# A change to a kernel

A Trainium2 kernel in raw Bass. Each change is traced through the code before it is run; then its result is given, and at the end why.

## The inputs

From the reference program:

~~~python
D_MODEL = 1024
BATCH = 1
SEQ = 512
DEPTH = 1
HEAD_DIM = 64
NSA_HEADS = 8
NSA_KV = 2
NSA_REP = NSA_HEADS // NSA_KV
RWKV_HEADS = 8
NSA_WIDTH = NSA_HEADS * HEAD_DIM
RWKV_WIDTH = RWKV_HEADS * HEAD_DIM
MIX_WIDTH = NSA_WIDTH + RWKV_WIDTH
KV_WIDTH = NSA_KV * HEAD_DIM
ROPE_DIM = HEAD_DIM // 4
ROPE_THETA = 500000.0
CMP_BLOCK = 32
CMP_STRIDE = 16
CMP_HIDDEN = 256
SEL_BLOCK = 64
SEL_TOPK = 8
WINDOW = 512
Q_BLOCK = 128
DECAY_RANK = 64
ICLR_RANK = 64
RWKV_SHIFT_WIDTH = 3 * RWKV_WIDTH + DECAY_RANK + ICLR_RANK
IN_SIZES = (NSA_WIDTH, KV_WIDTH, KV_WIDTH, KV_WIDTH, KV_WIDTH, KV_WIDTH, KV_WIDTH,
            3 * NSA_HEADS, NSA_WIDTH, RWKV_SHIFT_WIDTH, RWKV_WIDTH)
IN_WIDTH = sum(IN_SIZES)
SCALE = HEAD_DIM ** -0.5
RMS_EPS = 1e-6
GN_EPS = 64e-5
NEG_INF = -1e30
FORCE_BONUS = 1e3
DEPTH_2 = 2
CHUNK = 64
N_MIXERS = 2
MEM_LEN = 256
MEM_WIDTH = D_MODEL // 4
MEM_HEADS = 4
MEM_HEAD_DIM = MEM_WIDTH // MEM_HEADS
TOKEN_WIDTH = D_MODEL - MEM_WIDTH
GLA_HEADS = 4
def setup_inputs(seed=0):
    out = dict(first_inputs(seed))
    for name, value in second_inputs(seed + 1).items():
        if name != "x":
            out[name + "_2"] = value
    return out
def setup_inputs(seed=0):
    import zlib
    import numpy as np
    out = dict(_drawn_inputs(seed))
    spreads = {}
    factors = {'cmp_pos_k': 8.0,
     'decay_up': 8.0,
     'k_k': 3.784,
     'gn_b': 2.672,
     'mem_norm_2': 8.0,
     'gla_gate_b_2': 3.416,
     'gla_out_norm_2': 13.524,
     'mem_qk_norm_2': 8.0,
     'conv_b_2': 2.84}
    for name, (base, spread) in spreads.items():
        noise = np.random.default_rng([zlib.crc32(name.encode()), seed]).standard_normal(out[name].shape)
        drawn = base * np.exp(spread * noise) if base else spread * noise
        out[name] = __import__('jax').numpy.asarray(drawn.astype(out[name].dtype))
    for name, factor in factors.items():
        out[name] = (out[name] * factor).astype(out[name].dtype)
    return out
~~~

## The kernel

This version passes the check below. Parts that the changes do not touch are left out, as marked.

~~~python
import math
from contextlib import ExitStack
from dataclasses import dataclass
import numpy as np
import concourse.bass as bass
from concourse import mybir
F32 = mybir.dt.float32
F32R = mybir.dt.float32r
ACT = mybir.ActivationFunctionType
ALU = mybir.AluOpType
AX = mybir.AxisListType
P = 128
# ... lines 13 to 27 left out
CH = 64
NCH = T // CH
# ... lines 30 to 34 left out
GH, GK, GV = 4, 96, 192
# ... lines 36 to 81 left out
    for what in plan:
# ... lines 83 to 87 left out
    for what in plan:
# ... lines 89 to 132 left out
def product(nc, acc, left, right, first, last):
    nc.tensor.matmul(acc, lhsT=left[0], rhs=right[0], start=first, stop=False)
    nc.tensor.matmul(acc, lhsT=left[0], rhs=right[1], start=False, stop=False)
    return nc.tensor.matmul(acc, lhsT=left[1], rhs=right[0], start=False, stop=last)
class Gained:
# ... lines 138 to 153 left out
    def scalar(self, act):
# ... lines 155 to 157 left out
        for j in range(KD):
# ... lines 159 to 162 left out
            nc.scalar.activation(self.hi[:, j, :], self.x[:, j, :], ACT.Copy, scale=self.gain[:, j:j + 1]
# ... lines 164 to 174 left out
        if self.col is not None:
            act.wait_ge(self.s_ct, self.cols + 1)
            nc.scalar.activation(self.col[:, :], self.col_bank, ACT.Copy).then_inc(self.s_col, 1)
# ... lines 178 to 307 left out
        mm = product(self.nc, self.banks[half][b][:, :], self.ring.outputs(self.n0 + pos, kk % 2, b), self.src(self.order[kk]),
                     kk == 0, kk == KD - 1)
# ... lines 310 to 388 left out
class FeedForward:
# ... lines 390 to 492 left out
    def scalar(self, act):
# ... lines 494 to 496 left out
        for j in range(FT):
# ... lines 498 to 512 left out
            nc.scalar.activation(self.m_hi[:, j, :], self.m[:, :], ACT.Copy).then_inc(self.s_mh, 1)
# ... lines 514 to 536 left out
class LayerOneMemory:
    def __init__(self, nc, c):
# ... lines 539 to 547 left out
        self.kv = at("k", r + 2048 * RT_WA, "kv", [P, 4, NCH, CH])
# ... lines 549 to 562 left out
        self.en, self.vtok = at("f", x + 8192, "en", [P, 4, T]), at("n", x + 8192, "vtok", [P, 4, NCH, CH])
        s = Shelf(nc, "l1c", x + 16384)
        self.amx, self.ars, self.g_end = s.sb("amx", [P, 64]), s.sb("ars", [P, 64]), s.sb("gend", [P, 4, NCH])
        self.last = at("s", s.at, "last", [P, CH])
        self.mean, self.var = s.sb("mean", [P, 32]), s.sb("var", [P, 32])
        self.abk = at("b", b, "abk", [P, 4, 4, NCH, CH])
        self.w1 = at("n", b + 16384, "w1", [P, CMP_B // 2, CMP_H])
        s = Shelf(nc, "l1a", a)
        self.av = at("a", a, "av", [P, 4, NCH, CH])
# ... lines 572 to 574 left out
        self.mb = at("a", s.at, "mb", [P, 2, NCH, CH])
        self.s, self.s1, self.tmp = s.sb("s", [P, 2, 4, CH]), s.sb("s1", [P, 4, CH]), s.sb("tmp", [P, 4, CH])
        self.gt, self.gates = s.sb("gt", [24, T]), s.sb("gates", [P, TT, 24])
        self.mask_add, self.mask = s.sb("maskadd", [P, TT, 32]), s.sb("mask", [P, TT, 32])
# ... lines 579 to 582 left out
        self.g = at("g", s.at, "g", [P, 2, NCH, CH])
# ... lines 584 to 587 left out
        self.z, self.y = at("z", a + 36864, "z", [P, 4, NCH, CH]), at("y", a + 36864, "y", [P, 4, NCH, CH])
    def kr(self, rows, i, cs):
        return self.rt[rows, i:i + 5:4, cs]
class Sparse:
# ... lines 592 to 601 left out
    def __init__(self, nc, k, m, banks, hi, lo, projected, values):
# ... lines 603 to 608 left out
        (self.s_sw, self.s_t1, self.s_t2, self.s_rot, self.s_gs, self.s_gt, self.s_gate, self.s_xp, self.s_h, self.s_plain, self.s_ht, self.s_hid,
         self.s_kv, self.s_kc, self.s_zero, self.s_cs, self.s_d, self.s_mx, self.s_e, self.s_n, self.s_tr, self.s_pt, self.s_co,
         self.s_o) = sems(nc, "nsa", "sw", "t1", "t2", "rot", "gs", "gt", "gate", "xp", "h", "plain", "ht", "hid", "kv", "kc", "zero", "cs",
# ... lines 612 to 616 left out
    def begin(self, sp):
# ... lines 618 to 624 left out
        for kv, t0 in ((0, CT_KC), (1, CT_VC)):
            sp.dma_start(m.other[0:64, kv, :], m.ct[64:128, t0, :]).then_inc(self.i_other[kv], 16)
            sp.dma_start(m.other[64:128, kv, :], m.ct[0:64, t0, :]).then_inc(self.i_other[kv], 16)
# ... lines 628 to 633 left out
        sp.dma_start(m.mask[:, :, :], k["cmp_mask"]).then_inc(self.i_mm, 16)
    def load(self, sp, kv, i):
        c = slice(4 * i, 4 * i + 4)
        sp.dma_start(self.m.w1[:, c, :], self.k["w1v" if kv else "w1k"][:, c, :]).then_inc(self.i_w1[i], 16)
    def sync(self, sp):
        for what, n, i in self.order:
# ... lines 640 to 645 left out
        for what, n, i in self.order:
# ... lines 647 to 662 left out
        for what, n, i in self.order:
# ... lines 664 to 743 left out
    def hidden(self, pe, kv, i):
        m = self.m
        if i == 0:
            pe.wait_ge(self.s_xp, 4 * kv + 4)
        pe.wait_ge(self.i_w1[i], 16 * kv + 16)
        for j in range(4 * i, 4 * i + 4):
            mm = self.nc.tensor.matmul(self.b[kv][0:2 * CMP_N, 0:CMP_H], lhsT=m.xp[:, kv, :, :, j].rearrange("p g c -> p (g c)"),
# ... lines 751 to 786 left out
    def scalar(self, act):
        nc, m, b, N = self.nc, self.m, self.b, 64
        for what, n, i in self.order:
# ... lines 790 to 793 left out
            if what == "plain":
                act.wait_ge(self.s_h, 4 * n + 4)
                nc.scalar.activation(m.plain[:, n, :], b[n][0:2 * CMP_N, 0:CMP_H], ACT.Copy).then_inc(self.s_plain, 1)
# ... lines 797 to 803 left out
            if what == "unit":
                u = n - 2
                if 0 <= u < N:
# ... lines 807 to 810 left out
                    nc.scalar.activation(m.apt[:, u % 2, 0:w], b[2][:, 0:w], ACT.Copy).then_inc(self.s_apt, 1)
# ... lines 812 to 818 left out
            if what == "turn":
                act.wait_ge(self.s_tr, n + 1)
                nc.scalar.activation(m.pt[:, 4 * n:4 * n + 4, :], self.b[2 + n][:, :].rearrange("p (h q) -> p h q", h=4), ACT.Copy
                                     ).then_inc(self.s_pt, 1)
            if what == "mix":
# ... lines 824 to 826 left out
                nc.scalar.activation(self.hi[:, n, :], m.ct[:, CT_GN + n, :], ACT.Copy).then_inc(self.s_mhi, 1)
            yield
    def vector(self, dve):
        for what, n, i in self.order:
# ... lines 831 to 849 left out
            if what == "scores":
                self.masked(dve, n)
# ... lines 852 to 884 left out
    def inputs(self, dve, kv):
        m = self.m
        if kv == 0:
            dve.wait_ge(self.i_pos, 16)
            dve.wait_ge(self.s_rot, 2)
        for cross in range(2):
            if cross:
                dve.wait_ge(self.i_other[kv], 32)
            for half, rows in enumerate(HALVES):
                g = 1 - half if cross else half
                src = m.other[rows, kv, :] if cross else m.ct[rows, CT_KC + kv, :]
                ap = bass.AP(tensor=src.tensor, offset=src.offset + half, ap=[src.ap[0], [CMP_S, CMP_N], [2, CMP_B // 2]])
                self.nc.vector.tensor_tensor(
                    m.xp[rows, kv, g, :, :], ap, m.pos[rows, kv, :].unsqueeze(1).broadcast_to([64, CMP_N, CMP_B // 2]),
                    ALU.add).then_inc(self.s_xp, 1)
    def masked(self, dve, half):
        nc, m, C = self.nc, self.m, CMP_N
        if half == 0:
            dve.wait_ge(self.i_ma, 16)
            dve.wait_ge(self.i_mm, 16)
        dve.wait_ge(self.s_cs, 1)
        c = slice(16 * half, 16 * half + 16)
        s3 = m.sc[:, c, 0:C]
        nc.vector.tensor_tensor(s3.rearrange("p (h t) c -> p h t c", h=4),
                                self.b[half][:, :].rearrange("p (h t c) -> p h t c", h=4, t=TT)[:, :, :, 0:C],
                                m.mask_add[:, :, 0:C].unsqueeze(1).broadcast_to([P, 4, TT, C]), ALU.add).then_inc(self.s_d, 1)
        dve.wait_ge(self.s_d, 2 * half + 1)
        nc.vector.tensor_reduce(m.mx[:, c], s3, AX.X, ALU.max).then_inc(self.s_mx, 1)
        dve.wait_ge(self.s_mx, half + 1)
        nc.vector.tensor_tensor(s3, s3, m.mx[:, c].unsqueeze(2).broadcast_to([P, 16, C]), ALU.subtract).then_inc(self.s_d, 1)
    def softmax(self, dve):
# ... lines 916 to 921 left out
        nc.vector.tensor_tensor(s4, s4, m.mask[:, :, 0:C].unsqueeze(1).broadcast_to([P, 8, TT, C]), ALU.mult
# ... lines 923 to 956 left out
class Recurrent:
# ... lines 958 to 966 left out
    for n in range(26):
        order += [("level", n, 0)] + [("merge", n - 1, 0)] * (5 <= n <= 24)
    order += [("pre", n, 0) for n in range(8)] + [("gain", i, 0) for i in range(4)]
    for c in range(NCH):
        order += [("as", c, 0), ("u", c, 0), ("ds", c, 0), ("y", c, 0)]
    tail = len(order)
    order += [("mean", 0, 0), ("var", 0, 0)]
    last = len(order)
    order += [("out", i, 0) for i in range(4)]
    n = len(order)
    mixed = [RT_WA] + [RT_K + i for i in range(4)] + [RT_R + i for i in range(4)] + [RT_V + i for i in range(4)]
    levels = 6
    def __init__(self, nc, k, m, col, banks, hi, lo, sparse, s_in, projected):
        self.nc, self.k, self.m, self.col, self.b, self.hi, self.lo, self.sparse = nc, k, m, col, banks, hi, lo, sparse
        self.s_in, self.projected = s_in, projected
        self.i_lora, self.i_w0, self.i_ds, self.i_sm, self.i_la = sems(nc, "rf", "ilora", "iw0", "ids", "ism", "ila")
        (self.s_d, self.s_mix, self.s_th, self.s_w, self.s_sw, self.s_a, self.s_aa, self.s_sq, self.s_ss, self.s_max, self.s_ln,
         self.s_en, self.s_key, self.s_rk, self.s_g, self.s_eg, self.s_bs, self.s_fin) = sems(
            nc, "rf", "d", "mix", "th", "w", "sw", "a", "aa", "sq", "ss", "max", "ln", "en", "key", "rk", "g", "eg",
            "bs", "fin")
        (self.s_t, self.s_tc, self.s_p, self.s_pc, self.s_mb, self.s_lg, self.s_gc, self.s_dd, self.s_z, self.s_wv,
         self.s_dz) = sems(nc, "rc", "t", "tc", "p", "pc", "mb", "g", "gc", "dd", "z", "w", "dz")
        (self.s_pre, self.s_prec, self.s_as, self.s_rhs, self.s_pu, self.s_u, self.s_ds, self.s_s1, self.s_tmp, self.s_st,
         self.s_y, self.s_yc) = sems(nc, "rs", "pre", "prec", "as", "rhs", "pu", "u", "ds", "s1", "tmp", "st", "y", "yc")
        (self.s_sg, self.s_gb, self.s_gw, self.s_mean, self.s_cen, self.s_q, self.s_var, self.s_l, self.s_r, self.s_sc, self.s_ot,
         self.s_yn, self.s_m, self.s_mhi, self.s_mlo) = sems(nc, "ro", "sg", "gb", "gw", "mean", "cen", "q", "var", "l", "r",
                                                             "sc", "t", "yn", "m", "mhi", "mlo")
    def begin(self, sp):
        m, k = self.m, self.k
        sp.dma_start(m.lora[:, :], k["lora"]).then_inc(self.i_lora, 16)
        sp.dma_start(m.w0[:, :], k["w0"]).then_inc(self.i_w0, 16)
        sp.dma_start(m.dsum[:, :], k["decay_sum"]).then_inc(self.i_ds, 16)
    def sync(self, sp):
        for what, n, i in self.order:
            if what == "turn" and n == 0:
                sp.wait_ge(self.s_a, 4)
                sp.wait_ge(self.s_w, 4)
                sp.dma_start(self.m.small[:, :, :], self.k["small"]).then_inc(self.i_sm, 16)
                sp.dma_start(self.m.last[:, :], self.k["last"]).then_inc(self.i_la, 16)
            yield
# ... lines 1007 to 1012 stand in the diff
                                             ALU.subtract).then_inc(self.s_mlo, 1)
            yield
    def tensor(self, pe):
        nc, m, k, b = self.nc, self.m, self.k, self.b
        wa = m.rt[:, RT_WA, :]
        for what, n, i in self.order:
            if what == "decays":
                if n == 0:
                    pe.wait_ge(self.i_lora, 16)
                    pe.wait_ge(self.i_w0, 16)
                    pe.wait_ge(self.s_th, 1)
                if n >= 2:
                    pe.wait_ge(self.s_sw, n - 1)
                nc.tensor.matmul(b[n % 2][:, :], lhsT=wa[0:64, n * P:n * P + P], rhs=m.lora[0:64, :], start=True, stop=False)
                nc.tensor.matmul(b[n % 2][:, :], lhsT=k["ones"][0:1, :], rhs=m.w0[:, :], start=False, stop=True
                                 ).then_inc(self.s_w, 1)
            if what == "rates":
                if n >= 2:
                    pe.wait_ge(self.s_aa, n - 1)
                nc.tensor.matmul(b[2 + n % 2][:, :], lhsT=m.lora[64:128, n * P:n * P + P], rhs=wa[64:128, :],
                                 start=True, stop=True).then_inc(self.s_a, 1)
            if what == "squares":
                pe.wait_ge(self.s_sq, n + 1)
                if n < 2:
                    pe.wait_ge(self.s_sw, 4)
                else:
                    pe.wait_ge(self.s_max, n - 1)
                nc.tensor.matmul(b[n % 2][:, :], lhsT=k["heads"][:, :], rhs=m.eg[:, n, :], start=True, stop=True
                                 ).then_inc(self.s_ss, 1)
            if what == "decay":
                if n == 0:
                    pe.wait_ge(self.i_ds, 16)
                    pe.wait_ge(self.s_aa, 4)
                if n >= 2:
                    pe.wait_ge(self.s_eg, 2 * n - 2)
                for t in range(TT):
                    mm = nc.tensor.matmul(b[2 + n % 2][:, t * P:t * P + P], lhsT=m.sw[:, t, n * P:n * P + P], rhs=m.dsum[:, :],
                                          start=True, stop=True)
                mm.then_inc(self.s_g, 1)
# ... lines 1052 to 1062 left out
            if what == "level":
                if n < 4 * self.levels:
# ... lines 1065 to 1069 left out
            if what == "as":
                pe.wait_ge(self.s_st, n + 1)
# ... lines 1072 to 1085 left out
            if what == "ds":
                pe.wait_ge(self.s_u, n + 1)
                if n:
                    pe.wait_ge(self.s_tmp, n)
# ... lines 1090 to 1094 left out
            if what == "y":
                if n:
                    pe.wait_ge(self.s_yc, n)
                for j in range(4):
                    out = slice(CH * j, CH * j + CH)
                    for rows in HALVES:
                        nc.tensor.matmul(b[3][rows, out], lhsT=m.abk[rows, 3, j, n, :], rhs=m.vtok[rows, j, n, :],
                                         start=True, stop=False)
                    for rows in HALVES:
                        nc.tensor.matmul(b[3][rows, out], lhsT=m.abk[rows, 1, j, n, :], rhs=m.u[rows, n % 2, j, :],
                                         start=False, stop=False)
                    for rows in HALVES:
                        mm = nc.tensor.matmul(b[3][rows, out], lhsT=m.rt[rows, RT_R + j, n * CH:n * CH + CH],
                                              rhs=m.s[rows, n % 2, j, :], start=False, stop=True)
                mm.then_inc(self.s_y, 1)
            if what == "out":
                pe.wait_ge(self.s_sc, n + 1)
                for c in range(NCH):
                    for rows in HALVES:
                        mm = nc.tensor.matmul(b[n][rows, CH * c:CH * c + CH], lhsT=m.y[rows, n, c, :],
                                              rhs=k["ident"][rows, rows], start=True, stop=True)
                mm.then_inc(self.s_ot, 1)
            yield
    def turn(self, pe, n):
        m, i = self.m, n % 4
        src = m.rt[:, (RT_V, RT_B, RT_K)[n // 4] + i, :]
        if n == 0:
            pe.wait_ge(self.s_fin, 4)
        if n >= 2:
            pe.wait_ge(self.s_tc, n - 1)
        for c in range(NCH):
            for rows in HALVES:
                mm = self.nc.tensor.matmul(self.b[n % 2][rows, CH * c:CH * c + CH], lhsT=src[rows, c * CH:c * CH + CH],
                                           rhs=self.k["ident"][rows, rows], start=True, stop=True)
        mm.then_inc(self.s_t, 1)
    def pair(self, pe, n):
        m = self.m
        which, i, c0 = n // 8, n // 2 % 4, 4 * (n % 2)
        src = m.rt[:, (RT_B if which == 0 else RT_K) + i, :]
        if n >= 2:
            pe.wait_ge(self.s_pc, n - 1)
        for c in range(4):
            cs = slice((c0 + c) * CH, (c0 + c + 1) * CH)
            for rows in HALVES:
                mm = self.nc.tensor.matmul(
                    self.b[2 + n % 2][rows, 2 * CH * c:2 * CH * c + 2 * CH].rearrange("p (a t) -> p a t", a=2),
                    lhsT=src[rows, cs], rhs=m.kr(rows, i, cs), start=True, stop=True)
# ... lines 1142 to 1165 stand in the diff
                                               rhs=m.g[rows, n % 2, c, :], start=True, stop=True)
            mm.then_inc(self.s_dz, 1)
        pe.wait_ge(self.s_wv, n)
        for c in range(NCH):
            for rows in HALVES:
                mm = self.nc.tensor.matmul(self.b[3][rows, CH * c:CH * c + CH], lhsT=m.g[rows, n % 2, c, :],
                                           rhs=m.w[rows, i, c, :], start=True, stop=True)
        mm.then_inc(self.s_dd, 1)
    def pre(self, pe, n):
        m, which, i = self.m, n // 4, n % 4
        if n == 0:
            pe.wait_ge(self.s_wv, 24)
        if n >= 2:
            pe.wait_ge(self.s_prec, n - 1)
        for c in range(NCH):
            for rows in HALVES:
                left = m.abk[rows, 2, i, c, :] if which == 0 else m.ktok[rows, i, c, :]
                mm = self.nc.tensor.matmul(self.b[n % 2][rows, CH * c:CH * c + CH], lhsT=left, rhs=m.vtok[rows, i, c, :],
                                           start=True, stop=True)
        mm.then_inc(self.s_pre, 1)
    def scalar(self, act):
        nc, m, b, col = self.nc, self.m, self.b, self.col
        for what, n, i in self.order:
            if what == "low":
                act.wait_ge(self.s_mix, 1)
                nc.scalar.activation(m.rt[0:64, RT_WA, :], m.rt[0:64, RT_WA, :], ACT.Tanh).then_inc(self.s_th, 1)
            if what == "decays":
                act.wait_ge(self.s_w, n + 1)
                nc.scalar.activation(m.sw[:, n, :], b[n % 2][:, :], ACT.Sigmoid).then_inc(self.s_sw, 1)
            if what == "rates":
                act.wait_ge(self.s_a, n + 1)
                nc.scalar.activation(m.aa[:, n, :], b[2 + n % 2][:, :], ACT.Sigmoid, bias=col["a0"][:, n:n + 1]
                                     ).then_inc(self.s_aa, 1)
            if what == "squares":
                act.wait_ge(self.s_mix, n + 2)
                nc.scalar.activation(m.eg[:, n, :], m.rt[:, RT_K + n, :], ACT.Square, scale=col["k_k"][:, n:n + 1]
                                     ).then_inc(self.s_sq, 1)
            if what == "root":
                act.wait_ge(self.s_max, 4)
                nc.scalar.activation(m.eg[:, :, :], m.eg[:, :, :], ACT.Ln, scale=2.0 ** 32).then_inc(self.s_ln, 1)
                act.wait_ge(self.s_ln, 1)
                nc.scalar.activation(m.en[:, :, :], m.eg[:, :, :], ACT.Exp, scale=-0.5, bias=self.k["eps"][:, 2:3]
                                     ).then_inc(self.s_en, 1)
            if what == "decay":
                act.wait_ge(self.s_g, n + 1)
                act.wait_ge(self.s_rk, n + 1)
                nc.scalar.activation(m.eg[:, n, :], b[2 + n % 2][:, :], ACT.Exp).then_inc(self.s_eg, 1)
                nc.scalar.activation(m.en[:, n, :], b[2 + n % 2][:, :], ACT.Exp, scale=-1.0).then_inc(self.s_eg, 1)
            if what == "turn":
                out = (m.vtok, m.btok, m.ktok)[n // 4]
                if n == 0:
                    act.wait_ge(self.s_fin, 4)
                act.wait_ge(self.s_t, n + 1)
                nc.scalar.activation(out[:, n % 4, :, :], b[n % 2][:, :].rearrange("p (c t) -> p c t", t=CH), ACT.Copy
                                     ).then_inc(self.s_tc, 1)
            if what == "level" and n < 4 * self.levels:
# ... lines 1222 to 1228 stand in the diff
                if n >= 2:
                    act.wait_ge(self.s_y, n - 1)
                nc.scalar.activation(m.u[:, n % 2, :, :], b[1][:, 0:4 * CH].rearrange("p (i t) -> p i t", t=CH), ACT.Copy
                                     ).then_inc(self.s_u, 1)
            if what == "gate":
                act.wait_ge(*self.projected)
                nc.scalar.activation(m.ct[:, CT_G:CT_G + 4, :], m.ct[:, CT_G:CT_G + 4, :], ACT.Silu).then_inc(self.s_sg, 1)
            if what == "gain":
                act.wait_ge(self.s_gb, n + 1)
                nc.scalar.activation(m.ct[:, CT_G + n, :], m.ct[:, CT_G + n, :], ACT.Copy, scale=col["gn_w"][:, n:n + 1]
                                     ).then_inc(self.s_gw, 1)
            if what == "y":
                act.wait_ge(self.s_y, n + 1)
                nc.scalar.activation(m.y[:, :, n, :], b[3][:, 0:4 * CH].rearrange("p (i t) -> p i t", t=CH), ACT.Copy
                                     ).then_inc(self.s_yc, 1)
                if n >= 2:
                    self.square(act, n - 2)
            if what == "mean":
                self.square(act, NCH - 2)
                self.square(act, NCH - 1)
            if what == "var":
                act.wait_ge(self.s_var, NCH)
                nc.scalar.activation(m.var[:, :], m.var[:, :], ACT.Ln, scale=1.0 / HD, bias=self.k["eps"][:, 1:2]
                                     ).then_inc(self.s_l, 1)
                act.wait_ge(self.s_l, 1)
                nc.scalar.activation(m.var[:, :], m.var[:, :], ACT.Exp, scale=-0.5).then_inc(self.s_r, 1)
            if what == "out":
                act.wait_ge(self.s_m, n + 1)
                nc.scalar.activation(self.hi[:, 4 + n, :], m.ct[:, CT_G + n, :], ACT.Copy).then_inc(self.s_mhi, 1)
            yield
    def square(self, act, c):
        m = self.m
        act.wait_ge(self.s_cen, c + 1)
        if c >= 2:
            act.wait_ge(self.s_var, c - 1)
        self.nc.scalar.activation(m.ysq[:, c % 2, :, :], m.y[:, :, c, :], ACT.Square).then_inc(self.s_q, 1)
    def shift(self, dve, n):
        nc, m, j = self.nc, self.m, self.mixed[n]
        p, d = m.rt[:, j, :], m.mixd[:, n % 2, :]
        if n >= 2:
            dve.wait_ge(self.s_mix, n - 1)
        dve.wait_ge(self.s_in, n + 1)
        nc.vector.tensor_tensor(d[:, 1:T], p[:, 0:T - 1], p[:, 1:T], ALU.subtract)
        nc.vector.tensor_scalar(d[:, 0:1], p[:, 0:1], -1.0, None, ALU.mult).then_inc(self.s_d, 1)
        dve.wait_ge(self.s_d, n + 1)
        nc.vector.scalar_tensor_tensor(out=p, in0=d, scalar=self.col["mu"][:, j - RT_R:j - RT_R + 1], in1=p, op0=ALU.mult, op1=ALU.add
                                       ).then_inc(self.s_mix, 1)
    def vector(self, dve):
        nc, m, b = self.nc, self.m, self.b
        for what, n, i in self.order:
            if what == "low":
                self.shift(dve, 0)
            if what == "decays":
                self.shift(dve, 1 + n)
            if what == "rates":
                self.shift(dve, 5 + n)
            if what == "squares":
                self.shift(dve, 9 + n)
                dve.wait_ge(self.s_ss, n + 1)
                nc.vector.tensor_scalar(m.eg[:, n, :], b[n % 2][:, :], 1e-24, None, ALU.max).then_inc(self.s_max, 1)
            if what == "key":
                self.key(dve, n)
            if what == "decay":
                self.decay(dve, n)
            if what == "pair":
                which, j, c0 = n // 8, n // 2 % 4, 4 * (n % 2)
                if n == 0:
                    dve.wait_ge(self.i_sm, 16)
                    dve.wait_ge(self.i_la, 16)
                    dve.wait_ge(*self.projected)
                if n == 8:
                    dve.wait_ge(self.sparse.s_h, 8)
                dve.wait_ge(self.s_p, n + 1)
                dst = m.abk[:, 2 * which:2 * which + 2, j, c0:c0 + 4, :].rearrange("p a c t -> p c a t")
                nc.vector.tensor_tensor(dst, b[2 + n % 2][:, :].rearrange("p (c a t) -> p c a t", c=4, a=2),
                                        m.small[:, 0:2, :].unsqueeze(1).broadcast_to([P, 4, 2, CH]), ALU.mult
                                        ).then_inc(self.s_pc, 1)
# ... lines 1306 to 1316 stand in the diff
                if n == 0:
                    dve.wait_ge(self.sparse.s_co, 4)
                dve.wait_ge(self.s_pre, n + 1)
                nc.vector.tensor_copy((m.av if n < 4 else m.kv)[:, n % 4, :, :],
                                      b[n % 2][:, :].rearrange("p (c t) -> p c t", t=CH)).then_inc(self.s_prec, 1)
                if n == 7:
# ... lines 1323 to 1330 stand in the diff
            if what == "ds" and n < NCH - 1:
                dve.wait_ge(self.s_s1, n + 1)
                dve.wait_ge(self.s_ds, n + 1)
                nc.vector.tensor_tensor(m.tmp[:, :, :], b[2][:, 0:4 * CH].rearrange("p (i t) -> p i t", t=CH), m.s1[:, :, :],
                                        ALU.add).then_inc(self.s_tmp, 1)
# ... lines 1336 to 1341 stand in the diff
                if n == 0:
                    dve.wait_ge(self.s_sg, 1)
                g = m.bonus[:, n, :]
                nc.vector.scalar_tensor_tensor(out=g, in0=g, scalar=self.col["gn_b"][:, n:n + 1], in1=m.ct[:, CT_G + n, :],
                                               op0=ALU.add, op1=ALU.mult).then_inc(self.s_gb, 1)
            if what == "y":
                if n >= 1:
                    self.centre(dve, n - 1)
                if n >= 3:
                    self.variance(dve, n - 3)
            if what == "mean":
                self.centre(dve, NCH - 1)
                for c in (NCH - 3, NCH - 2):
                    self.variance(dve, c)
            if what == "var":
                self.variance(dve, NCH - 1)
            if what == "out":
                yn, g = m.yn[:, n, :], m.ct[:, CT_G + n, :]
                if n == 0:
                    dve.wait_ge(self.s_r, 1)
                    self.scale(dve, 0)
                if n < 3:
                    self.scale(dve, n + 1)
                dve.wait_ge(self.s_ot, n + 1)
                dve.wait_ge(self.s_gw, 4)
                nc.vector.tensor_tensor(yn, b[n][:, :], g, ALU.mult).then_inc(self.s_yn, 1)
                dve.wait_ge(self.s_yn, n + 1)
                nc.vector.tensor_tensor(g, yn, m.bonus[:, n, :], ALU.add).then_inc(self.s_m, 1)
            yield
    def centre(self, dve, c):
        nc, m = self.nc, self.m
        y, mean = m.y[:, :, c, :], m.mean[:, 4 * c:4 * c + 4]
        dve.wait_ge(self.s_yc, c + 1)
        nc.vector.tensor_reduce(mean, y, AX.X, ALU.add).then_inc(self.s_mean, 1)
        dve.wait_ge(self.s_mean, c + 1)
        nc.vector.scalar_tensor_tensor(out=y, in0=mean.unsqueeze(2).broadcast_to([P, 4, CH]), scalar=-1.0 / HD, in1=y,
                                       op0=ALU.mult, op1=ALU.add).then_inc(self.s_cen, 1)
    def variance(self, dve, c):
        dve.wait_ge(self.s_q, c + 1)
        self.nc.vector.tensor_reduce(self.m.var[:, 4 * c:4 * c + 4], self.m.ysq[:, c % 2, :, :], AX.X, ALU.add
                                     ).then_inc(self.s_var, 1)
    def scale(self, dve, i):
        y = self.m.y[:, i, :, :]
        self.nc.vector.tensor_tensor(y, y, self.m.var[:, i:i + 29:4].unsqueeze(2).broadcast_to([P, NCH, CH]), ALU.mult
                                     ).then_inc(self.s_sc, 1)
    def key(self, dve, j):
        nc, m, col = self.nc, self.m, self.col
        r, kk, key = m.rt[:, RT_R + j, :], m.rt[:, RT_KK + j, :], m.rt[:, RT_K + j, :]
        tmp = m.mixd[:, j % 2, :]
        if j == 0:
            dve.wait_ge(self.s_mix, 13)
            dve.wait_ge(self.s_en, 1)
            dve.wait_ge(self.s_aa, 4)
        nc.vector.scalar_tensor_tensor(out=kk, in0=key, scalar=col["k_k"][:, j:j + 1], in1=m.en[:, j, :], op0=ALU.mult,
                                       op1=ALU.mult).then_inc(self.s_key, 1)
        nc.vector.tensor_scalar(tmp, m.aa[:, j, :], -1.0, col["k_a"][:, j:j + 1], ALU.add, ALU.mult).then_inc(self.s_key, 1)
        dve.wait_ge(self.s_key, 4 * j + 2)
        nc.vector.scalar_tensor_tensor(out=key, in0=tmp, scalar=1.0, in1=key, op0=ALU.add, op1=ALU.mult).then_inc(self.s_key, 1)
        dve.wait_ge(self.s_key, 4 * j + 3)
        nc.vector.scalar_tensor_tensor(out=m.bonus[:, j, :], in0=r, scalar=col["r_k"][:, j:j + 1], in1=key, op0=ALU.mult,
                                       op1=ALU.mult).then_inc(self.s_rk, 1)
        nc.vector.tensor_tensor(m.aa[:, j, :], m.aa[:, j, :], kk, ALU.mult).then_inc(self.s_key, 1)
    def decay(self, dve, j):
        nc, m = self.nc, self.m
        r, key, v = (m.rt[:, t + j, :] for t in (RT_R, RT_K, RT_V))
        eg, en = m.eg[:, j, :], m.en[:, j, :]
        dve.wait_ge(self.s_eg, 2 * j + 2)
        dve.wait_ge(self.s_key, 4 * j + 4)
        dve.wait_ge(self.s_rk, j + 1)
        nc.vector.tensor_tensor(r, r, eg, ALU.mult)
        nc.vector.tensor_tensor(key, key, en, ALU.mult)
        nc.vector.tensor_tensor(m.aa[:, j, :], m.aa[:, j, :], en, ALU.mult)
        k3 = m.rt[:, RT_KK + j, :].rearrange("p (c t) -> p c t", t=CH)
        g3 = eg.rearrange("p (c t) -> p c t", t=CH)
        nc.vector.scalar_tensor_tensor(out=k3[:, :, 1:CH], in0=k3[:, :, 1:CH], scalar=-1.0, in1=g3[:, :, 0:CH - 1],
                                       op0=ALU.mult, op1=ALU.mult)
        nc.vector.tensor_scalar(k3[:, :, 0], k3[:, :, 0], -1.0, None, ALU.mult)
        nc.vector.tensor_copy(m.g_end[:, j, :], g3[:, :, CH - 1])
        dve.wait_ge(self.s_bs, j + 1)
        nc.vector.tensor_tensor(m.bonus[:, j, :], self.b[j % 2][:, :], v, ALU.mult).then_inc(self.s_fin, 1)
# ... lines 1422 to 1442 stand in the diff
            nc.vector.tensor_tensor(m.z[:, i, :, :], self.b[2][:, :].rearrange("p (c t) -> p c t", t=CH), m.z[:, i, :, :], ALU.add
                                    ).then_inc(self.s_z, 1)
        dve.wait_ge(self.s_dd, n - 3)
        nc.vector.tensor_tensor(m.w[:, i, :, :], self.b[3][:, :].rearrange("p (c t) -> p c t", t=CH), m.w[:, i, :, :], ALU.add
                                ).then_inc(self.s_wv, 1)
class MemoryNorm:
    n = 3
    def __init__(self, nc, tag, k, mem_gain, mem, m_hi, m_lo, sqm, m_rstd, m_col, m_bank, col_bank, k_gain, gain, s_in):
        self.nc, self.k, self.mem_gain = nc, k, mem_gain
        self.mem, self.hi, self.lo, self.sqm = mem, m_hi, m_lo, sqm
        self.m_rstd, self.m_col = m_rstd, m_col
        self.m_bank, self.col_bank = m_bank, col_bank
        self.k_gain, self.gain, self.s_in = k_gain, gain, s_in
        (self.i_mem, self.s_hi, self.s_lo, self.s_msq, self.s_mss, self.s_ln, self.s_r, self.s_ct, self.s_col,
         self.s_g) = sems(nc, tag, "imem", "hi", "lo", "msq", "mss", "ln", "r", "ct", "col", "g")
    def pair(self, j):
        return self.hi[:, j, :], self.lo[:, j, :]
    def ready(self, pe, j):
        pe.wait_ge(self.s_lo, j + 1)
    def begin(self, sp):
        sp.dma_start(self.mem[:, :, :], self.k["mem"]).then_inc(self.i_mem, 16)
    def sync(self, sp):
        return
        yield
    def split(self, act):
        for j in range(KD):
            self.nc.scalar.activation(self.hi[:, j, :], self.mem[:, j, :], ACT.Copy, scale=self.mem_gain[:, j:j + 1]
                                      ).then_inc(self.s_hi, 1)
    def scalar(self, act):
        nc = self.nc
        act.wait_ge(self.i_mem, 16)
        self.split(act)
        for j in range(4):
            nc.scalar.activation(self.sqm[:, j, :], self.mem[:, j, :], ACT.Square).then_inc(self.s_msq, 1)
        yield
        for j in range(4, KD):
            act.wait_ge(self.s_mss, j - 3)
            nc.scalar.activation(self.sqm[:, j % 4, :], self.mem[:, j, :], ACT.Square).then_inc(self.s_msq, 1)
        act.wait_ge(self.s_mss, KD)
# ... lines 1482 to 1487 left out
        nc.scalar.activation(self.m_col[:, :], self.col_bank[:, 0:2], ACT.Copy).then_inc(self.s_col, 1)
# ... lines 1489 to 1522 left out
class MemoryAgain:
# ... lines 1524 to 1541 left out
    def scalar(self, act):
        act.wait_ge(*self.free)
        for j in range(KD):
            if j % 4 == 0:
                act.wait_ge((self.i_a, self.i_b)[j // 4], 16)
            self.nc.scalar.activation(self.hi[:, j, :], self.tile(j), ACT.Copy, scale=self.gain[:, j:j + 1]
# ... lines 1548 to 1564 left out
class JoinedNorm:
# ... lines 1566 to 1569 left out
        self.hi, self.lo, self.sq, self.rows, self.r1, self.rstd, self.banks = hi, lo, sq, rows, r1, rstd, banks
# ... lines 1571 to 1579 left out
    def scalar(self, act):
        nc = self.nc
        for j in range(KD):
# ... lines 1583 to 1586 left out
            if j >= KD // 2:
                for i in (2 * j - KD, 2 * j - KD + 1):
                    nc.scalar.activation(self.hi[:, i, :], self.x[:, i, :], ACT.Copy, scale=self.both[:, i:i + 1]
# ... lines 1590 to 1599 left out
        nc.scalar.activation(self.rows, self.rows, ACT.Exp, scale=-0.5).then_inc(self.s_row, 1)
        act.wait_ge(self.s_wide, 1)
        nc.scalar.activation(self.rstd[:, :], self.banks[1][:, :], ACT.Copy).then_inc(self.s_rstd, 1)
        act.wait_ge(self.s_wide, 2)
        nc.scalar.activation(self.r1[:, :], self.banks[0][:, :], ACT.Copy).then_inc(self.s_r1, 1)
        yield
        act.wait_ge(self.s_ct, 1)
        nc.scalar.activation(self.col[:, :], self.col_bank, ACT.Copy).then_inc(self.s_col, 1)
# ... lines 1608 to 1666 left out
class Bias:
    n = 6
    def __init__(self, nc, tag, k, shelf, strip, lam, banks, small, banks_free):
        self.nc, self.k, self.strip, self.lam = nc, k, strip, lam
        self.table, self.bucket = shelf.sb("table", [RB, DH]), shelf.sb("bucket", [RB, REL])
        self.row, self.lv = shelf.sb("row", [DH, REL]), shelf.sb("lv", [1, 2, 2, HD])
# ... lines 1673 to 1682 left out
    def begin(self, sp):
# ... lines 1684 to 1686 left out
        sp.dma_start(self.lv[:, :, :, :].rearrange("p a b d -> p (a b d)"), k["lam"]).then_inc(self.i_l, 16)
# ... lines 1688 to 1726 left out
    def vector(self, dve):
        nc, lv, lam = self.nc, self.lv, self.lam
        dve.wait_ge(self.i_l, 16)
        nc.vector.tensor_tensor(self.prod[:, :, :], lv[:, :, 0, :], lv[:, :, 1, :], ALU.mult).then_inc(self.s_d, 1)
# ... lines 1731 to 1796 left out
class MemoryAttention:
# ... lines 1798 to 1811 left out
    def scalar(self, act):
# ... lines 1813 to 1823 left out
        for s in range(N + 3):
# ... lines 1825 to 1835 left out
            if 0 <= u < N:
# ... lines 1837 to 1839 left out
                nc.scalar.activation(self.pt[:, u % 2, :], self.b_t[:, :], ACT.Copy).then_inc(self.s_pt, 1)
            yield
        for j in range(2):
            act.wait_ge(self.s_tr, self.j0 + j + 1)
            nc.scalar.activation(self.hi[:, j, :], self.b_s[j][:, :], ACT.Copy).then_inc(self.s_hi, 1)
# ... lines 1845 to 1941 left out
class DiffAttention:
# ... lines 1943 to 1980 left out
    def lift(self, act, h):
        act.wait_ge(self.s_ss, 2 * h + 1)
        self.nc.scalar.activation(self.rq[:, h % 3, :], self.b_t[:, 0:8], ACT.Copy).then_inc(self.s_lift, 1)
# ... lines 1984 to 2001 left out
    def scalar(self, act, a, b):
        nc, N = self.nc, len(self.units)
        for what, n in self.order[a:b]:
# ... lines 2005 to 2010 left out
            if what == "turn":
                act.wait_ge(self.s_tr, n + 1)
                nc.scalar.activation(self.hi[:, n, :], self.b_t[:, :], ACT.Copy, scale=self.og[:, 0:1]).then_inc(self.s_mhi, 1)
# ... lines 2014 to 2016 left out
    def exponentials(self, act, n):
        nc, N = self.nc, len(self.units)
        u = n - 2
        if 0 <= u < N:
# ... lines 2021 to 2025 left out
            nc.scalar.activation(self.pt[:, u % 2, 0:w], self.b_t[:, 0:w], ACT.Copy).then_inc(self.s_pt, 1)
# ... lines 2027 to 2055 left out
        for i, (what, n) in enumerate(self.order[a:b], a):
# ... lines 2057 to 2121 left out
        for what, n in self.order[a:b]:
# ... lines 2123 to 2196 left out
        for what, n in self.order[a:b]:
# ... lines 2198 to 2216 left out
class Projection:
# ... lines 2218 to 2282 left out
    def vector(self, dve, guard, before=()):
# ... lines 2284 to 2292 left out
        self.left = work
    def copy(self, act, job):
# ... lines 2295 to 2297 left out
        for t in range(job.width):
            self.nc.scalar.activation(job.outs[:, t, :], job.banks[t // 2][:, (t % 2) * SLAB:(t % 2) * SLAB + SLAB], ACT.Copy,
# ... lines 2300 to 2338 left out
    after = {1: [0, 1, 2], 3: [3, 4, 5]}
# ... lines 2340 to 2352 left out
class GatedLinear:
    order = gated_order()
    def __init__(self, nc, tag, k, s, over, t_over, la_over, small, qk, s_evd, qk_at, vt, s_eva, v_at, r_at, gated, hi, lo, banks, gain, norm, memory,
# ... lines 2356 to 2373 left out
        self.S, self.o = over.sb("S", [GK, 2, NCH - 1, GV]), over.sb("o", [P, TT, 2, GV])
        self.i_in = sems(nc, tag, "igw", "igb", "ipre", "ipast", "ifut")
        (self.s_z, self.s_ab, self.s_ex, self.s_ln, self.s_la, self.s_g, self.s_eg, self.s_v, self.s_s, self.s_sc, self.s_st,
         self.s_kt, self.s_kc, self.s_ms, self.s_o, self.s_kv, self.s_f, self.s_oc, self.s_q, self.s_l, self.s_r, self.s_on,
         self.s_sg, self.s_tr, self.s_m, self.s_mhi, self.s_mlo) = sems(
            nc, tag, "z", "ab", "ex", "ln", "la", "g", "eg", "v", "s", "sc", "st", "kt", "kc", "ms", "o", "kv", "f", "oc", "q",
# ... lines 2380 to 2383 left out
        for what, h, i in self.order[a:b]:
# ... lines 2385 to 2394 left out
        for what, h, i in self.order[a:b]:
# ... lines 2396 to 2404 left out
        for what, h, i in self.order[a:b]:
# ... lines 2406 to 2420 left out
    def gates(self, pe):
# ... lines 2422 to 2427 left out
        for t in range(TT):
            z = self.banks[t][:, 0:GH * GK]
            nc.tensor.matmul(z, lhsT=self.qk[96:112, 0, t * P:t * P + P], rhs=self.gw[96:112, :], start=True, stop=False)
            nc.tensor.matmul(z, lhsT=self.k["ones"][96:97, :], rhs=self.gb[96:97, :], start=False, stop=True
                             ).then_inc(self.s_z, 1)
# ... lines 2433 to 2453 left out
    def turn(self, pe, h):
        pe.wait_ge(self.s_st, h + 1)
# ... lines 2456 to 2460 left out
    def state(self, pe, h, i):
# ... lines 2462 to 2467 left out
        for c in range(2 * i, min(2 * i + 2, NCH - 1)):
# ... lines 2469 to 2500 left out
    def scalar(self, act, a, b):
        nc = self.nc
        for what, h, i in self.order[a:b]:
            if what == "gates":
                for t in range(TT):
                    act.wait_ge(self.s_z, t + 1)
# ... lines 2507 to 2524 left out
            if what == "turn":
# ... lines 2526 to 2528 left out
                nc.scalar.activation(self.kdt[:, h % 2, :, :], self.X[:, 0:TT * GK].rearrange("p (t c) -> p t c", t=TT),
                                     ACT.Copy).then_inc(self.s_kc, 1)
# ... lines 2531 to 2538 left out
            if what == "mix":
                act.wait_ge(self.s_m, h + 1)
                nc.scalar.activation(self.hi[:, h, :], self.tile(h), ACT.Copy).then_inc(self.s_mhi, 1)
            yield
    def evacuate(self, act, h, f):
# ... lines 2544 to 2547 left out
        nc.scalar.activation(self.o[:, 2 * f:2 * f + 2, h % 2, :], self.W[:, 0:2 * GV].rearrange("p (t d) -> p t d", t=2),
                             ACT.Copy).then_inc(self.s_oc, 1)
# ... lines 2550 to 2560 left out
        for what, h, i in self.order[a:b]:
# ... lines 2562 to 2597 left out
    def pick(self, dve, h):
# ... lines 2599 to 2611 left out
        nc.vector.tensor_tensor(self.ke[:, h % 2, :].rearrange("p (c t) -> p c t", t=CH),
                                self.qk[0:GK, GH + h, :].rearrange("p (c t) -> p c t", t=CH),
                                ends.unsqueeze(2).broadcast_to([GK, NCH, CH]), ALU.mult).then_inc(self.s_st, 1)
    def step(self, dve, h, i):
        nc = self.nc
        ends = self.eg[:, h % 2, :].rearrange("p (c t) -> p c t", t=CH)
        for c in range(2 * i, min(2 * i + 2, NCH - 1)):
            kv = (self.Y, self.Z)[c % 2][0:GK, 0:GV]
            dve.wait_ge(self.s_o, 7 * h + c + 1)
            if c == 0:
                nc.vector.tensor_copy(self.S[:, h % 2, 0, :], kv).then_inc(self.s_kv, 1)
                continue
            dve.wait_ge(self.s_kv, 7 * h + c)
            nc.vector.scalar_tensor_tensor(out=self.S[:, h % 2, c, :], in0=self.S[:, h % 2, c - 1, :],
                                           scalar=ends[:, c, CH - 1:CH], in1=kv, op0=ALU.mult, op1=ALU.add
# ... lines 2627 to 2683 left out
class Layer:
    def __init__(self, proj, rows, ff, slots=(), s_slot=None, opening=()):
        self.proj, self.rows, self.ff, self.slots, self.s_slot = proj, rows, ff, dict(slots), s_slot
# ... lines 2687 to 2703 left out
    def vector(self, dve, before=()):
        proj, rows = self.proj, self.rows
# ... lines 2706 to 2713 left out
        yield from rows[0].vector(dve, lambda: proj.left)
# ... lines 2715 to 2723 left out
class PassedLayer:
    def __init__(self, proj, rows, ff, slots=(), s_slot=None, opening=()):
        self.proj, self.rows, self.ff, self.slots, self.s_slot = proj, rows, ff, dict(slots), s_slot
# ... lines 2727 to 2742 left out
    def vector(self, dve, before=()):
        proj, rows = self.proj, self.rows
# ... lines 2745 to 2752 left out
        yield from rows[0].vector(dve, lambda: proj.left)
# ... lines 2754 to 2794 left out
        rows = []
# ... lines 2796 to 2829 left out
    D4, S = banks[0:4], banks[4:8]
# ... lines 2831 to 2835 left out
    before = JoinedNorm(nc, "jn", u.norms, k, x, col(C_FINAL), col(C_ATT), both, Shelf(nc, "jn", sc_at + 9216), c.hi, c.lo, c.sq[:, 0:2, :], sqb[0:2, 0, :], c.sm,
                        c.rstd, S[0:2], c.col, S[3][:, 292:296], u.s_x, ring.s_mm, u.base + 8)
# ... lines 2838 to 2887 left out
    rows = [PassedRows(nc, u.s_stop, 2, ring, ring.add(a["w_out20"]), (D4, [S[0], S[1], S[3], S[2]]), src, OUT_ORDER, ready, x,
                       u.s_x, free)]
    after = u.norm(1, C_FFN, banks[4], u.s_x, lambda j: 8 + j + 1, rows[0].n0)
# ... lines 2891 to 2905 left out
def third_layer(u, low, kt1, vt1, at_k1, at_v1):
# ... lines 2907 to 2914 left out
    s.at += 4 * (2 * (NCH - 1) * GV + TT * 2 * GV)
    D4, S = banks[4:8], banks[0:4]
    done = low.ff.down[1].n0 + low.ff.down[1].tiles
    before = u.norm(2, C_ATT + 24, S[0], u.s_x, lambda j: 16 + j + 1, low.ff.down[0].n0, S[3][:, 292:296])
# ... lines 2919 to 2964 left out
    rows = u.output(6, a["w_out21"], src, OUT_ORDER, ready, (D4, S))
    after = u.norm(3, C_FFN + 24, S[0], u.s_x, lambda j: 24 + j + 1, rows[0].n0)
# ... lines 2967 to 3026 left out
def first_layer(nc, k, a, col, cols, x, c, m, banks):
    D4, S = banks[0:4], banks[4:8]
# ... lines 3029 to 3066 left out
    with nc.Block() as block:
        @block.sync
        def _(sp):
# ... lines 3070 to 3081 left out
            sp.wait_ge(recurrent.s_rhs, NCH)
# ... lines 3083 to 3093 left out
        def _(dve):
# ... lines 3095 to 3102 left out
            for _ in proj.left:
# ... lines 3104 to 3108 left out
            dve.wait_ge(recurrent.s_y, NCH)
# ... lines 3110 to 3158 left out
def shape_constants():
    f = np.float32
    c = {}
    c["ident"] = np.eye(P, dtype=f)
    pair = np.kron(np.eye(2, dtype=f), np.ones((HD, HD), f))
# ... lines 3164 to 3223 left out
def lay_out(a):
# ... lines 3225 to 3236 left out
    for s in "kv":
# ... lines 3238 to 3240 left out
    x["cmp_pos"] = np.stack([a["cmp_pos_" + s][0].reshape(CMP_B // 2, P).T for s in "kv"], 1)
# ... lines 3242 to 3291 left out
~~~

## The check

Each version is built for the chip and then run in the instruction-level simulator with its race detector on. The run must end, and the outputs must be finite and agree with the reference within bounds. A version can fail by a data race, a semaphore race, a deadlock, NaN or inf, wrong values, a read of memory that it has not written, or a refusal by the build. The simulator fills memory that was never written with NaN and refuses most reads of bytes that still belong to an earlier tile.

## Change 1, to the kernel above

~~~diff
--- before.py
+++ after.py
@@ -1007,6 +1007,20 @@
     def gpsimd(self, pool):
         m = self.m
         for what, n, i in self.order:
+            if what == "level":
+                if n == 0:
+                    pool.wait_ge(self.i_sm, 16)
+                    pool.wait_ge(self.i_la, 16)
+                    pool.wait_ge(self.s_pc, 16)
+                    self.masked(pool, 0)
+                if n + 1 < 4 * self.levels:
+                    self.masked(pool, n + 1)
+            if what == "as":
+                pool.wait_ge(self.s_st, n + 1)
+                if n:
+                    pool.wait_ge(self.s_tmp, n)
+                self.nc.gpsimd.tensor_tensor(m.s1[:, :, :], m.s[:, n % 2, :, :], m.kv[:, :, n, :], ALU.add
+                                             ).then_inc(self.s_s1, 1)
             if what == "out":
                 pool.wait_ge(self.s_mhi, n + 1)
                 self.nc.gpsimd.tensor_tensor(self.lo[:, 4 + n, :], m.ct[:, CT_G + n, :], self.hi[:, 4 + n, :].bitcast(F32),
@@ -1142,24 +1156,30 @@
         mm.then_inc(self.s_p, 1)
     def level_g(self, pe, n):
         m, lv, i = self.m, n // 4, n % 4
-        pe.wait_ge(self.s_mb, n + 1)
+        if lv:
+            pe.wait_ge(self.s_mb, n + 1)
+        else:
+            pe.wait_ge(self.s_wv, n + 1)
         if n < 2:
             pe.wait_ge(self.s_tc, 12)
         else:
             pe.wait_ge(self.s_gc, n - 1)
-        if lv:
-            pe.wait_ge(self.s_z, n - 3)
+        if lv >= 2:
+            pe.wait_ge(self.s_z, n - 7)
         for c in range(NCH):
             for rows in HALVES:
+                left = m.mb[rows, n % 2, c, :] if lv else m.w[rows, i, c, :]
                 rhs = m.z[rows, i, c, :] if lv else self.k["ident"][rows, rows]
-                mm = self.nc.tensor.matmul(self.b[n % 2][rows, CH * c:CH * c + CH], lhsT=m.mb[rows, n % 2, c, :], rhs=rhs,
-                                           start=True, stop=True)
+                mm = self.nc.tensor.matmul(self.b[n % 2][rows, CH * c:CH * c + CH], lhsT=left, rhs=rhs, start=True, stop=True)
         mm.then_inc(self.s_lg, 1)
     def level_d(self, pe, n):
         m, lv, i = self.m, n // 4, n % 4
         pe.wait_ge(self.s_gc, n + 1)
         if lv < self.levels - 1:
-            pe.wait_ge(self.s_z, n)
+            if n == 4:
+                pe.wait_ge(self.s_pc, 16)
+            else:
+                pe.wait_ge(self.s_z, n - 4)
             for c in range(NCH):
                 for rows in HALVES:
                     mm = self.nc.tensor.matmul(self.b[2][rows, CH * c:CH * c + CH], lhsT=m.w[rows, i, c, :],
@@ -1222,7 +1242,8 @@
                 act.wait_ge(self.s_lg, n + 1)
                 if n >= 6:
                     act.wait_ge(self.s_dd, n - 5)
-                nc.scalar.activation(m.g[:, n % 2, :, :], b[n % 2][:, :].rearrange("p (c t) -> p c t", t=CH), ACT.Copy
+                out = m.g[:, n % 2, :, :] if n >= 4 else m.z[:, n, :, :]
+                nc.scalar.activation(out, b[n % 2][:, :].rearrange("p (c t) -> p c t", t=CH), ACT.Copy
                                      ).then_inc(self.s_gc, 1)
             if what == "u":
                 act.wait_ge(self.s_pu, n + 1)
@@ -1306,11 +1327,8 @@
             if what == "level":
                 if n == 0:
                     dve.wait_ge(self.s_pc, 16)
-                    self.masked(dve, 0)
                 if n >= 6:
                     self.update(dve, n - 2)
-                if n + 1 < 4 * self.levels:
-                    self.masked(dve, n + 1)
                 if n < 4:
                     self.update(dve, n)
             if what == "pre":
@@ -1323,8 +1341,6 @@
                     nc.vector.memset(m.s[:, 0, :, :], 0.0).then_inc(self.s_st, 1)
                     dve.wait_ge(self.s_prec, 8)
             if what == "as":
-                dve.wait_ge(self.s_st, n + 1)
-                nc.vector.tensor_tensor(m.s1[:, :, :], m.s[:, n % 2, :, :], m.kv[:, :, n, :], ALU.add).then_inc(self.s_s1, 1)
                 dve.wait_ge(self.s_as, n + 1)
                 nc.vector.tensor_tensor(m.rhs[:, n % 2, :, :], b[0][:, 0:4 * CH].rearrange("p (i t) -> p i t", t=CH),
                                         m.av[:, :, n, :], ALU.add).then_inc(self.s_rhs, 1)
@@ -1336,6 +1352,7 @@
                 dve.wait_ge(self.s_tmp, n + 1)
                 if n:
                     dve.wait_ge(self.s_y, n)
+                    dve.wait_ge(self.s_s1, n)
                 nc.vector.tensor_tensor(m.s[:, (n + 1) % 2, :, :], m.tmp[:, :, :],
                                         m.g_end[:, :, n].unsqueeze(2).broadcast_to([P, 4, CH]), ALU.mult).then_inc(self.s_st, 1)
             if what == "gain":
@@ -1422,21 +1439,19 @@
     def mask(self, lv):
         v = self.m.small[:, 3 + lv, :] if lv < 5 else self.m.last[:, :]
         return v.unsqueeze(1).broadcast_to([P, NCH, CH])
-    def masked(self, dve, n):
+    def masked(self, pool, n):
         m, lv, i = self.m, n // 4, n % 4
-        if n >= 2:
-            dve.wait_ge(self.s_lg, n - 1)
+        if n >= 6:
+            pool.wait_ge(self.s_lg, n - 1)
         if 2 <= n < 6:
-            dve.wait_ge(self.s_wv, n - 1)
-        self.nc.vector.tensor_tensor(m.mb[:, n % 2, :, :], m.abk[:, 0, i, :, :], self.mask(lv), ALU.mult).then_inc(self.s_mb, 1)
+            pool.wait_ge(self.s_wv, n - 1)
+        self.nc.gpsimd.tensor_tensor(m.mb[:, n % 2, :, :], m.abk[:, 0, i, :, :], self.mask(lv), ALU.mult).then_inc(self.s_mb, 1)
     def update(self, dve, n):
         nc, m, lv, i = self.nc, self.m, n // 4, n % 4
         eye = m.small[:, 2, :].unsqueeze(1).broadcast_to([P, NCH, CH])
         if lv == 0:
             dve.wait_ge(self.s_mb, n + 1)
             nc.vector.tensor_tensor(m.w[:, i, :, :], m.mb[:, n % 2, :, :], eye, ALU.add).then_inc(self.s_wv, 1)
-            dve.wait_ge(self.s_gc, n + 1)
-            nc.vector.tensor_tensor(m.z[:, i, :, :], m.g[:, n % 2, :, :], eye, ALU.add).then_inc(self.s_z, 1)
             return
         if lv < self.levels - 1:
             dve.wait_ge(self.s_dz, n - 3)
~~~

### Trace

1. The diff, hunk by hunk.
- `gpsimd`: Pool gains `masked(0..23)` (writes `m.mb`, increments `s_mb`) and, at "as", the sum `m.s1 = m.s + m.kv` with `s_s1`.
- `level_g`: level 0 waits on `s_wv`, reads `m.w` instead of `m.mb`; the `s_z` wait becomes `n - 7` from level 2. Banks `b[0]`, `b[1]`.
- `level_d`: n = 4 waits for `s_pc` 16, others for `s_z` at `n - 4`. Bank `b[2]`.
- ACT "level": n < 4 copies into `m.z[:, n]`, later n into `m.g`.
- DVE "level": both `masked` calls go.
- DVE "as": the `s1` sum and its `s_st` wait go.
- DVE "ds": an `s_s1` wait at n is added.
- `masked` runs on gpsimd with the `s_lg` wait from n = 6. `update` at level 0 loses its `z` write, the `s_gc` wait and four `s_z` increments.

2. Level 0 arithmetic. The old form took G = mb^T through the identity and set `z = g + eye`. The new form writes `w = mb + eye` and multiplies `lhsT=m.w` by the identity, giving w^T = mb^T + I. Shapes stay 64 by 64 per half and chunk. `m.w` was already a stationary operand in `level_d`, and the identity already the moving one here. `m.z` has shape [P, 4, NCH, CH], so `m.z[:, n, :, :]` matches the copied view. Values agree.

3. Does level 0 see written `w`? `level_g(0)` waits `s_wv` 1 and `level_g(3)` waits 4. `update(n)` increments `s_wv` once each, after `dve.wait_ge(self.s_mb, n + 1)`. Every read follows its write.

4. The `mb` slots, `n % 2`. Slot readers are now `update(n)` for n < 4 and `level_g(n)` for n >= 4.
- n = 0, 1: first uses, after `s_pc` 16.
- n = 2: waits `s_wv` 1, so `update(0)` has read slot 0.
- n = 5: waits `s_wv` 4, so `update(3)` has read slot 1.
- n = 6: waits `s_lg` 5, so `level_g(4)` is done.
- n = 23: waits `s_lg` 22, so `level_g(21)` is done.
Dropping the `s_lg` wait for 2 to 5 is sound because level 0 matmuls no longer touch `mb`.

5. Inputs of Pool's `masked`. `m.abk[:, 0]` is written by DVE "pair" and covered by `s_pc` 16. `m.small` and `m.last` are covered by `i_sm` 16 and `i_la` 16. All operands are in SBUF, with equal partition ranges and shapes [P, NCH, CH], so the GpSimd ban on PSUM is not touched. Pool keeps one partition lane per value, so the Trainium skill's GPSIMD warning about one core reading another core's partitions does not apply.

6. The `s_z` counts. It now counts only `update(4..19)`, 16 in all; `update(n)` gives `n - 3`.
- `level_g(8)` needs `z[0]` of `update(4)`: count 1 = 8 - 7.
- `level_g(23)` needs `update(19)`: count 16 = 23 - 7.
- `level_g(4)` needs ACT's `z[0]`; its wait `s_gc` 3 covers copy 0. `level_g(7)` waits `s_gc` 6 and needs copy 3, count 4.
- `level_d(5)` needs bank 2 drained by `update(4)`: count 1 = 5 - 4. `level_d(19)` waits 15, which `update(18)` gives.
- `level_d(4)` needs bank 2 free of the "pair" evacuations: `s_pc` 16.
All the counts fit.

7. Is `w` ready in `level_d`? For n = 4, PE has already passed `s_wv` 4 in `level_g(3)`. For n = 8, `s_z` 4 comes from `update(7)`, queued behind `update(4)`'s `w` write on DVE. The Trainium skill calls the DVE queue strict FIFO, with the next op held until the pipe empties. The second half of `level_d` still waits `s_wv` at n. The dependence closes.

8. `z` changes writer from DVE to ACT. Can `update(4)` modify `z[0]` before the copy lands or while PE reads it? It waits `s_dz` 1 from `level_d(4)`, which waited `s_gc` 5 and follows `level_g(4)` on PE, where matmuls complete in order. ACT's own write at n = 0 follows `s_lg` 1, then `s_wv` 1, then `update(0)`, so earlier DVE work and waits stand before it. The aliased `y` is written only after `s_y`, far later than the last `z` read.

9. The `g` slots. First writes are now n = 4 and 5. At n = 6 ACT waits `s_dd` 1, given by `level_d(4)`; at n = 23 it waits 18, given by `level_d(21)`. DVE no longer reads `g`. Banks 0 and 1 are reused behind `s_gc` at `n - 1`, unchanged.

10. Can the level loop lock up? At entry 0 Pool issues masks 0 and 1, DVE `update(0)`, PE `level_g(0)`. At entry 1 Pool needs `s_wv` 1, which exists. At entry 5 Pool's mask 6 needs `s_lg` 5 from entry 4. At entry 6 DVE's `update(4)` needs merge 4, placed at entry 5; merge 5 then needs `s_z` 1 from it. ACT's copy 6 needs `s_dd` 1 from merge 4. Each wait points to an earlier entry or an upstream engine of the same one. Pool's merge with the other rows is in left-out lines; its body yields once per entry like the others.

11. Pool's `s1` sum. For n = 0 it waits only `s_st` 1. Are the `kv` writes visible? The memset carrying that increment stands after the "pre" 7 copy on DVE: `nc.vector.memset(m.s[:, 0, :, :], 0.0).then_inc(self.s_st, 1)`. By the strict FIFO and the per-op drain of step 7, the copies have ended. For n = 3, `s_st` 4 comes from "ds" 2 and `s_tmp` 3 says the previous `s1` was consumed. For n = 7, `s_st` 8 and `s_tmp` 7 both come from "ds" 6, so no hang.

12. Overwriting `s`. "ds" n writes slot `(n + 1) % 2`, last read on Pool by sum n - 1. "ds" has already waited `s_s1` at n + 1, so the added wait at n is redundant. PE's reads in "y" remain covered by `s_y` at n.

13. The tail of the sum. Trip 7's `s1` is consumed by nobody, as "ds" stops at n = 6. Formerly it stood before the last `rhs` on DVE, so `s_rhs` 8 implied its end. Now `s_rhs` 8 descends from `s_st` 8 through PE and says nothing about Pool's last sum. The block has `sp.wait_ge(recurrent.s_rhs, NCH)`, and what it then loads is left out. If that lands on `kv`, `s1` or `s`, it races with Pool's last sum. "y" 7 still reads `s[7 % 2]` then, so `s` is an unlikely target; `av` fits the name of the semaphore, but `kv` cannot be excluded. No printed line shows an overlap.

14. Bank and semaphore ownership. `s_mb` and `s_s1` each have Pool as their sole incrementer, `s_z` only DVE, `s_gc` only ACT. No PSUM bank gains a new engine.

15. Weighing. No printed line yields a fault. The riskiest printed access is ACT's new write of `m.z`, closed for its readers by `s_gc` at `n - 1` and for the later DVE update by `dve.wait_ge(self.s_dz, n - 3)`. The residual danger is a data race from Pool's unordered last sum against a load after `s_rhs` 8. The forecast is a pass, with that race as the main reserve.

Verdict before the run: it passes the check (chance of passing: 73 in 100).

### Result

The version failed with a data race.

~~~text
RaceCondition: Single-core race (core 0)
WRITE(b_whi_50) without proper synchronization with prior op READ(l1a_s_95) which is Pool instruction #79, but this WRITE is only synchronized with Pool instructions through #76.
Prior Instruction I-6302 :  PL TensorTensor wait:S[rs_tmp]>=7 out=[dt.float32@l1a_s1_96_set:[[256, 128], [1, 256]]] in=[dt.float32@l1a_s_95_set+256:[[512, 128], [1, 256]], dt.float32@l1k_kv_66_set+448:[[2048, 128], [512, 4], [1, 64]]] op=AluOpType.add  update:S[rs_s1]++1
Current Instruction I-5426 : DVE TensorCopy wait:S[b_mm]>=29 out=[dt.float32r@b_whi_50_set:[[4096, 128], [1, 1024]]] in=[dt.float32@b_raw_49_set+2048:[[3072, 128], [1, 1024]]]  update:S[b_whi]++1
~~~

## Trying a fix

Step 13 found Pool's unordered last sum. Instruction #79, I-6302, waiting `s_tmp` 7, is trip 7; the overwriter is DVE's I-5426 into `b_whi_50`, ordered only through #76, rather than a load. Nothing consumes `s1` then, so dropping that trip frees `s`, `kv` and `s1` for every later writer.

~~~diff
--- before.py
+++ after.py
@@ -1016,5 +1016,5 @@
                 if n + 1 < 4 * self.levels:
                     self.masked(pool, n + 1)
-            if what == "as":
+            if what == "as" and n < NCH - 1:
                 pool.wait_ge(self.s_st, n + 1)
                 if n:
~~~

The last Pool sum becomes trip 6. DVE's "ds" 6 waits for `s_s1` 7 before its own write, so later DVE work and anything behind `s_rhs` 8 follow that sum. `s_s1` now ends at 7, which is the highest printed wait. A wait for 8 in a left-out line would hang, and another early reuse of Pool's operands might have been hidden; both look unlikely. Chance of passing: 90 in 100.

The patched version passed the check.

The run confirms that the reported race is gone and that no printed or left-out wait needed an eighth `s_s1`. It was not run on a chip. Dropping the dead sum cures the fault, adds no order and gives up only unused work; the rest stays on Pool. The run does not prove that Pool's `kv` reads behind the memset see landed data on a chip: a wait for `s_prec` 8 before Pool's first sum would order them directly.

## Why change 1 failed

The rule comes from the message and the code: reused bytes need an order against every earlier accessor. The engines run in parallel and synchronise only through semaphores. Before the change the sum stood on DVE's own queue, in front of the last `rhs`, so `s_rhs` 8 implied its end, and DVE's wait for `s_y` 8 carried that back through PE. On a chip the racing read is harmless, its result being dead. The same instruction also writes `s1`, allocated just after `s` and likely reused too; a late write there could spoil what the new owner had written.

The trace in hindsight. Step 13 found the unconsumed eighth sum but did not follow it to the reuse of `s`. It followed only `sp.wait_ge(recurrent.s_rhs, NCH)`, called `s` "an unlikely target" and ended "No printed line shows an overlap". The printed `dve.wait_ge(recurrent.s_y, NCH)` was never examined. It marks a likely hand-over to DVE work once PE has finished with `s`, and no printed line there has a counterpart for Pool. Step 15 turned an unordered last access into a pass.

The `s_rhs` doubt of step 13 is gone in the patched version, since sum 6 lies before `s_st` 8.

Step 11 closed `kv` visibility with the per-op drain. The Trainium skill says the drain is not a data-visibility fence. `dve.wait_ge(self.s_prec, 8)` stands after the memset that raises `s_st`, and Pool has no such wait. The message does not name this pair, and the patched version keeps it. Step 7 leaned on the same drain, but `s_wv` counts close it.

To carry over. When an instruction moves to another engine, look at its last trip: if no wait consumes its final increment, or a later one of the new engine, a reuse of its operands by another engine, in later stages too, may be unordered where a waited later increment on the old queue ordered it.
